# A change to a kernel

A Trainium2 kernel in raw Bass. Each change is traced through the code before it is run; then its result is given, and at the end why.

## The inputs

From the reference program:

~~~python
D_MODEL = 1024
BATCH = 1
SEQ = 128
DEPTH = 2
DEC_BATCH = 1
DEC_SEQ = 512
PAST_LEN = 128
GRID_W = 64
ML_HEADS = 4
ML_DH = D_MODEL // 8
ML_W = ML_HEADS * ML_DH
CHUNK = 128
DA_HEADS = 4
DA_DQK = D_MODEL // 16
DA_DV = 2 * DA_DQK
DA_QK_W = DA_HEADS * 2 * DA_DQK
DA_W = DA_HEADS * DA_DV
Q_BLOCK = 128
ROPE_BASE = 10000.0
ROPE_AX = DA_DQK // 2
RW_HEADS = 8
RW_N = 64
RW_W = RW_HEADS * RW_N
RW_LORA_W = 64
RW_LORA_A = 64
RW_LORA_G = 128
DECAY_SCALE = 0.6065306597
N_BRANCH = 3
BR_W = ML_W
N_EXPERTS = 16
CAPACITY = 2
EXPERT_FF = D_MODEL
EPS = 1e-6
ML_PROJ = 4 * ML_W + 4 * ML_HEADS
DA_PROJ = 2 * DA_QK_W + DA_W
RW_PROJ = 3 * RW_W + 2 * RW_LORA_W + 2 * RW_LORA_A + RW_LORA_G
GATE_PROJ = N_BRANCH * D_MODEL
PROJ_W = ML_PROJ + DA_PROJ + RW_PROJ + GATE_PROJ
kernel_name = 'hybrid_mlstm_diffattn_rwkv7_ec_diffusion_step'
~~~

The reference program's inputs, by name, type and shape:

~~~text
x_prompt: float32 [1, 128, 1024]
x_sample: float32 [1, 512, 1024]
cache_diff_k: float32 [1, 2, 4, 2, 128, 64]
cache_diff_v: float32 [1, 2, 4, 128, 128]
state_mlstm_C: float32 [1, 2, 2, 4, 128, 128]
state_mlstm_n: float32 [1, 2, 2, 4, 128]
state_mlstm_m: float32 [1, 2, 2, 4]
state_rwkv: float32 [1, 2, 2, 8, 64, 64]
c: float32 [1, 1024]
c_ctx: float32 [1024]
norm1_g: float32 [2, 1024]
norm2_g: float32 [2, 1024]
w_mod: float32 [2, 1024, 6144]
b_mod: float32 [2, 6144]
w_in: float32 [2, 1024, 8592]
ml_gate_b: float32 [2, 16]
ml_norm_g: float32 [2, 512]
da_qn_g: float32 [2, 64]
da_kn_g: float32 [2, 64]
da_lam_q: float32 [2, 2, 64]
da_lam_k: float32 [2, 2, 64]
da_subln_g: float32 [2, 128]
rw_mu: float32 [2, 1920]
rw_w0: float32 [2, 2, 512]
rw_w_up: float32 [2, 2, 64, 512]
rw_a0: float32 [2, 2, 512]
rw_a_up: float32 [2, 2, 64, 512]
rw_g_up: float32 [2, 128, 512]
rw_kk_s: float32 [2, 512]
rw_ka: float32 [2, 512]
rw_rk: float32 [2, 512]
rw_ln_g: float32 [2, 512]
w_branch: float32 [2, 3, 512, 1024]
w_out: float32 [2, 1024, 1024]
w_router: float32 [2, 1024, 16]
ex_w1: float32 [2, 16, 1024, 1024]
ex_w3: float32 [2, 16, 1024, 1024]
ex_w2: float32 [2, 16, 1024, 1024]
~~~

## The kernel

This version passes the check below. Parts that the changes do not touch are left out, as marked.

~~~python
from collections import namedtuple
from contextlib import ExitStack, contextmanager
import numpy as np
import concourse.bass as bass
from concourse import mybir
ALU = mybir.AluOpType
ACT = mybir.ActivationFunctionType
F32 = mybir.dt.float32
F32R = mybir.dt.float32r
U32 = mybir.dt.uint32
AX_X = mybir.AxisListType.X
P = 128
DEPTH = 2
D = 1024
KB = D // P
CTX, LAT = 128, 512
NT = (CTX + LAT) // P
TOK = CTX + LAT
HALF = TOK // 2
PAD = TOK + 4
H = 4
E = 16
DH = 128
ML_W = H * DH
GRID_W = 64
DQK = 64
RN = 64
# ... lines 28 to 30 left out
SLOTS = CAP_C + CAP_L
# ... lines 32 to 46 left out
COL = {}
# ... lines 48 to 50 left out
    COL[_name] = (_width, _width + _n)
# ... lines 52 to 102 left out
def stage(nc, *names):
    with ExitStack() as ctx:
        sems = [ctx.enter_context(nc.semaphore(n, num=STAGE_SEMS + i)) for i, n in enumerate(names)]
        yield namedtuple("Semaphores", names)(*sems)
        nc.all_engine_barrier(sems_to_clear=range(STAGE_SEMS, STAGE_SEMS + len(names)))
# ... lines 108 to 119 left out
def half(n):
    return slice(n * HALF, (n + 1) * HALF)
# ... lines 122 to 124 left out
        def _(sp):
            for n, (dst, src) in enumerate(pairs):
                sp.dma_start(dst, src).then_inc(st.loaded, 16)
            sp.wait_ge(st.loaded, 16 * len(pairs))
# ... lines 129 to 136 left out
        lane(nc.vector.scalar_tensor_tensor(out=s, in0=s, scalar=1.0, in1=gain, op0=ALU.add, op1=ALU.mult), wait=cond == 1)
# ... lines 138 to 146 left out
            def _(sp):
                for i in range(4):
                    sp.dma_start(w[:, 2 * i:2 * i + 2], g.ins["w_mod"][l, 0, :, 2 * i:2 * i + 2]).then_inc(loaded[i], 16)
                    if i == 0:
                        sp.dma_start(g.col[:], g.ins["col"][l]).then_inc(st.par_loaded, 16)
                        sp.dma_start(bias[:], g.ins["b_mod"][l, :, 0]).then_inc(st.bias_loaded, 16)
                for t in range(NT):
                    sp.dma_start(g.x[:, t], g.x_rows[tile(t), :]).then_inc(st.x_loaded, 16)
                sp.wait_ge(st.par_loaded, 16)
                sp.wait_ge(st.x_loaded, 16 * NT)
            @block.tensor
            def _(pe):
                for k in range(KB):
                    if k % 2 == 0:
                        pe.wait_ge(loaded[k // 2], 16)
                    for c in range(4):
                        m = nc.tensor.matmul(g.ps[32 * c:32 * c + 32, 0, :], g.cond_wide[:, k, :], w[:, k, c, :], start=k == 0, stop=k == KB - 1)
                m.then_inc(st.rows_ready, 1)
                pe.wait_ge(st.rows_taken, 1)
                for b in range(4):
                    m = nc.tensor.transpose(g.ps[:, 1, b * P:(b + 1) * P], rows[:, b * P:(b + 1) * P], g.c["ident"])
                m.then_inc(st.cols_ready, 1)
            @block.vector
            def _(dve):
                lane = Lane(dve, st.chain)
                dve.wait_ge(st.bias_loaded, 16)
                dve.wait_ge(st.rows_ready, 1)
                lane(nc.vector.tensor_tensor(rows[:], g.ps[:, 0, :], bias[:], ALU.add), st.rows_taken)
                dve.wait_ge(st.cols_ready, 1)
                for s in range(2):
                    lane(nc.vector.tensor_copy(mod_of(g, s), mod_columns(g, 1, s)), wait=s == 1)
                dve.wait_ge(st.par_loaded, 16)
                finish_scale(nc, g, lane, 0)
# ... lines 180 to 215 left out
            def _(pe):
                for t in range(NT):
                    pe.wait_ge(st.xn_ready, t + 1)
                    if t >= 4:
                        pe.wait_ge(st.low_taken, t - 3)
                        pe.wait_ge(st.high_taken, t - 3)
                    for k in range(KB):
                        m = nc.tensor.transpose(g.ps[:, 2 * (t % 4) + k // 4, (k % 4) * P:(k % 4 + 1) * P], xn[:, t, k * P:(k + 1) * P], g.c["ident"])
                    m.then_inc(st.xt_ready, 1)
# ... lines 225 to 255 left out
        def sb(name, shape):
            return mem.enter_context(nc.sbuf_tensor(name, shape, F32))
        w = sb("ml_gate_w", [P, KB, 32])
        pre = sb("ml_pre", [P, NT, 16])
        tmp = sb("ml_tmp", [P, 3, NT, 8])
# ... lines 261 to 266 left out
        mu = sb("ml_mu", [P, NT, 8])
# ... lines 268 to 300 left out
                def project(n):
                    if 2 <= n < 6:
                        pe.wait_ge(st.proj_taken, n - 1)
                    m = project_ml(nc, g, n, 4 + n % 2 if n < 6 else 6 + (n - 6) // 4)
                    if n < 6:
                        m.then_inc(st.proj_ready, 1)
                    elif n >= 9:
                        m.then_inc(st.v_ready, 1)
# ... lines 309 to 435 left out
        def sb(name, shape):
            return mem.enter_context(nc.sbuf_tensor(name, shape, F32))
# ... lines 438 to 487 left out
            def _(pool):
                p = nc.gpsimd
                p.memset(power[:], -0.5).then_inc(st.power_ready, 1)
                pool.wait_ge(st.power_ready, 1)
                for h in range(H):
                    pool.wait_ge(st.ss_ready, h + 1)
                    p.tensor_scalar(stat[:, 2], stat[:, 1], 1.0 / DH, EPS, ALU.mult, ALU.add).then_inc(st.mean_ready, 1)
                    pool.wait_ge(st.mean_ready, h + 1)
                    p.tensor_tensor(stat[:, 3], stat[:, 2], power[:], ALU.pow).then_inc(st.inv_ready, 1)
                    pool.wait_ge(st.inv_ready, h + 1)
# ... lines 498 to 626 left out
                def keys(h, signal):
                    lane(s.copy(kv[h % 2][:, 0:4, 0:DH], g.ps[:, 1, :].rearrange("p (t c) -> p t c", t=4)))
                    lane(s.copy(kv[h % 2][:, 4, 0:DH], g.ps[:, 3, 0:P]), signal)
# ... lines 630 to 776 left out
def attention_heads(nc, g, l):
    NK = NT + 1
    with ExitStack() as mem:
        def sb(name, shape):
            return mem.enter_context(nc.sbuf_tensor(name, shape, F32))
# ... lines 782 to 821 left out
            def _(act):
                act.wait_ge(st.sums_ready, 1)
                nc.scalar.activation(lam2[:, 2:4], lam2[:, 0:2], ACT.Exp).then_inc(st.exps_ready, 1)
        with stage(nc, "cache_k_loaded0", "cache_k_loaded1", "cache_v_loaded0", "cache_v_loaded1", "proj_ready", "v_ready", "ss_ready", "mean_ready", "inv_ready", "qk_ready",
# ... lines 826 to 828 left out
            keys = lambda T: P if T % NT == 0 else NT * P
            bank_of = lambda h, t: t if h == 0 else 7
            @block.sync
            def _(sp):
                for h in range(H):
                    if h >= 2:
                        sp.wait_ge(st.o_ready, NT * (h - 1))
                    sp.dma_start(kT[:, h % 2, TOK:TOK + P], g.ins["cache_k"][l, h]).then_inc(cache_k_loaded[h % 2], 16)
                    sp.dma_start(val[:, h % 2, NT], g.ins["cache_v"][l, h]).then_inc(cache_v_loaded[h % 2], 16)
# ... lines 838 to 849 stand in the diff
            def _(pool):
                p = nc.gpsimd
# ... lines 852 to 876 left out
            def _(pe):
                def project(h, t, part):
                    if part == 0:
                        if t == 0:
                            arrived = pe.snap(l * (16 * H) + h * 16 + 16)
                            pe.wait_ge(g.w_da_loaded, arrived)
# ... lines 883 to 888 left out
                    if part:
                        m.then_inc(st.proj_ready, 1)
# ... lines 891 to 906 left out
                def scores(T):
                    h, t = T // NT, T % NT
                    for m in range(2):
                        if T:
                            pe.wait_ge(st.prob_ready, 2 * (T - 1) + m + 1)
# ... lines 912 to 929 left out
                for T in range(H * NT):
# ... lines 931 to 947 left out
                    if h and t == 1:
                        pe.wait_ge(st.yT_taken, 2 * h)
# ... lines 950 to 955 stand in the diff
                            project(h + 1, 1, 1)
                        elif t + 1 < NT:
                            project(h + 1, t + 1, 1)
# ... lines 959 to 961 left out
                    if T:
                        pe.wait_ge(st.o_taken, T)
# ... lines 964 to 970 stand in the diff
                s = nc.scalar
                def values(h, t):
                    act.wait_ge(st.proj_ready, NT * h + t + 1)
# ... lines 974 to 976 left out
                    lane(s.copy(val[:, h % 2, t], g.ps[:, bank_of(h, t), 2 * P:3 * P]), wait=False)
# ... lines 978 to 1103 left out
def merge(nc, g, l):
    PIECES = 3 * KB
    with ExitStack() as mem:
        def sb(name, shape, dt=F32):
            return mem.enter_context(nc.sbuf_tensor(name, shape, dt))
# ... lines 1109 to 1115 left out
        part = sb("merge_part", [P, HALF])
# ... lines 1117 to 1127 left out
        with stage(nc, *[f"w{i}_loaded" for i in range(6)], "out0_loaded", "out1_loaded", "out2_loaded", "out3_loaded", "gate0_loaded", "gate1_loaded", "x_loaded",
# ... lines 1129 to 1187 left out
            def _(act):
                lane = Lane(act, st.act_chain)
                def highs(piece, q):
                    if q == 0:
                        act.wait_ge(loaded[piece % 6], 32 * (piece // 6 + 1))
                        if piece >= 2:
                            act.wait_ge(st.proj_ready, 2 * piece - 2)
# ... lines 1195 to 1197 left out
                for p in range(2):
                    for k in range(KB):
                        if p == 0 and k % 4 == 0:
                            highs(0, k // 4)
                        lane(nc.scalar.copy(hh[:, k, half(p)], g.hT[:, k, half(p)]), st.hh_ready, wait=k == KB - 1)
                for n in range(2 * PIECES):
# ... lines 1204 to 1207 left out
                    if n >= 2:
                        act.wait_ge(st.taken, n - 1)
                    lane(nc.scalar.activation(sg[:, n % 2], g.ps[:, 2 * (n % 4), 0:HALF], ACT.Sigmoid), st.sig_ready)
            @block.vector
            def _(dve):
# ... lines 1213 to 1218 left out
                for p in range(2):
                    for k in range(KB):
# ... lines 1221 to 1223 left out
                        lane(v.tensor_tensor(hl[:, k, half(p)], g.hT[:, k, half(p)], hh[:, k, half(p)], ALU.subtract), st.hl_ready, wait=k == KB - 1)
                for n in range(2 * PIECES):
# ... lines 1226 to 1231 left out
                    dve.wait_ge(st.proj_ready, n + 1)
# ... lines 1233 to 1249 left out
PHALF = PAD // 2
INNER = slice(1, PAD - 1)
PIECES = ((0, slice(0, CTX), slice(1, 1 + CTX)), (0, slice(CTX, HALF), slice(CTX + 3, HALF + 3)), (1, slice(0, HALF), slice(HALF + 3, TOK + 3)))
def shift_mix(nc, lane, z, s, out, mu_half, mu_rest, tmp, signal=None):
    v = nc.vector
# ... lines 1255 to 1329 stand in the diff
    who, tiles = (lambda c: chunk[c % NC][0]), (lambda c: chunk[c % NC][1:])
    hh = [slice(0, RN), slice(RN, P)]
    both_blocks = [(j, d, B) for j in range(2) for d in range(2) for B in range(2)]
    of = lambda slot, d: 2 * slot + d
    phalf = lambda p: slice(p * PHALF, (p + 1) * PHALF)
    VT, K, EP, R, BS, NORM, UPA, UPG, UPW, V = 0, 2, 4, 6, 8, 10, 12, 16, 18, 22
# ... lines 1336 to 1342 stand in the diff
    with ExitStack() as mem:
        def sb(name, shape):
            return mem.enter_context(nc.sbuf_tensor(name, shape, F32))
        w, z, src = g.w_rw, g.z, g.src
        up = sb("rw_up", [P, 2, 3, P])
        tmp = sb("rw_tmp", [P, PAD])
# ... lines 1349 to 1378 left out
        ysq = tmp[:, 0:TOK].rearrange("p (t c) -> p t c", t=NT)
        room = g.x[:].rearrange("p t d -> p (t d)")
        ac = room[:, 0:4 * P].rearrange("p (b j d t) -> p b j d t", b=2, j=2, d=2)
        bd = room[:, 4 * P:12 * P].rearrange("p (b j d q t) -> p b j d q t", b=2, j=2, d=2, q=2)
        states = room[:, 12 * P:26 * P]
        S0 = room[:, 12 * P:18 * P].rearrange("p (w d c) -> p w d c", w=3, d=2)
# ... lines 1385 to 1393 stand in the diff
                   "tok_ready", "tok_taken",
                   "sq2_ready", "sq2_taken", "sq2_eye_ready", "third_ready", "sq4_ready", "sq4_taken", "first3_taken", "upd_ready", "x_taken", "t_ready", "t_masked",
                   "scaled", "rhs_ready", "rhs_taken", "sk_ready", "sk_taken", "inc_ready", "mid_ready", "out_ready", "out_taken", "state_ready", "state_stored", "act_chain", "dve_chain") as st, nc.Block() as block:
            up_loaded, state_loaded = (st.up_loaded0, st.up_loaded1), (st.state_loaded0, st.state_loaded1)
            side_ready, side_taken = (st.side_ready0, st.side_ready1), (st.side_taken0, st.side_taken1)
# ... lines 1399 to 1406 left out
            def _(sp):
                sp.dma_start(up[:, 0], g.ins["w_up"][l, 0]).then_inc(up_loaded[0], 16)
                sp.wait_ge(st.zeroed, 2)
                for h in range(H):
                    if h >= 2:
                        sp.wait_ge(st.scaled, scaled_count(NC * (h - 2) + 1))
                    for j in range(2):
                        sp.dma_start(S[hh[j], h % 2, 1, :, hh[j]], g.ins["rw_state"][l, h, hh[j]]).then_inc(state_loaded[h % 2], 16)
                    if h + 1 < H:
                        if h:
                            sp.wait_ge(side_ready[1], before(h - 1, UPG + 1) + 1)
                        sp.dma_start(up[:, (h + 1) % 2], g.ins["w_up"][l, h + 1]).then_inc(up_loaded[(h + 1) % 2], 16)
                        sp.wait_ge(side_ready[1], before(h - 1, V + 1) + 1)
                        sp.dma_start(w[:], g.ins["w_rw"][l, h + 1]).then_inc(g.w_rw_loaded, 16)
                    sp.wait_ge(st.state_ready, h + 1)
                    for j in range(2):
                        sp.dma_start(g.outs["rw_state"][l, h, hh[j]], S[hh[j], h % 2, 0, :, hh[j]]).then_inc(st.state_stored, 16)
# ... lines 1424 to 1429 stand in the diff
            def _(pe):
                mm = nc.tensor.matmul
# ... lines 1432 to 1436 left out
                def project(h, i, q):
                    which, p = {K: (1, 0), K + 1: (1, 1), R: (0, 0), R + 1: (0, 1), V: (2, 0), V + 1: (2, 1)}[i]
                    bank = g.ps[:, 7 * (i % 2), 0:HALF]
# ... lines 1440 to 1446 stand in the diff
                    if q == 3:
                        m.then_inc(side_ready[i % 2], 1)
                def ups(h, i):
# ... lines 1450 to 1459 stand in the diff
                    pe.wait_ge(st.sq_ready, h + 2)
                    for i in (NORM, NORM + 1):
                        mm(side(h, i)[:, 0:PHALF], g.c["pair"], sq[:, phalf(i % 2)], start=True, stop=True).then_inc(side_ready[i % 2], 1)
                def bonus_sums(h):
                    pe.wait_ge(st.bonus_ready, h + 1)
                    for i in (BS, BS + 1):
                        mm(side(h, i)[:, 0:PHALF], g.c["pair"], bonus[:, phalf(i % 2)], start=True, stop=True).then_inc(side_ready[i % 2], 1)
                def values(h):
# ... lines 1468 to 1472 left out
                    nc.tensor.transpose(side(h, VT + 1)[:, 0:P], src[:, 3, pad_tile(4)], g.c["ident"]).then_inc(side_ready[1], 1)
# ... lines 1474 to 1594 left out
                def right_side(c, part):
# ... lines 1596 to 1611 left out
                    for d in (part, 1 - part)[::-1]:
                        B = turn(part, d)
# ... lines 1614 to 1616 left out
                def solve(c, part):
# ... lines 1618 to 1620 left out
                    for j in range(2):
                        for d in range(2):
                            B = turn(part, d)
                            m = mm(g.ps[B, 5, (2 + j) * RN:(3 + j) * RN], F[B, j, d], rhs[B, part, j], start=True, stop=True)
                    m.then_inc(st.sk_ready, 1)
                def increment(c, part):
# ... lines 1627 to 1631 left out
                    for q in (1, 0):
                        for j in range(2):
                            for d in range(2):
                                B = turn(part, d)
# ... lines 1636 to 1638 left out
                def output(c):
# ... lines 1640 to 1651 left out
                    def inside(d, j, B):
                        part = B ^ d
                        alone = n == 0 and part == 0
                        to = g.ps[hh[B], 5 + d, j * RN:(j + 1) * RN]
                        mm(to, ac[hh[B], c % 2, j, d], sk[hh[B], part, j], start=alone, stop=False)
                        return mm(to, bd[hh[B], c % 2, j, d, 1], vt[hh[B], h % 2, tiles(c)[d], hh[j]], start=False, stop=alone or j == 1)
                    order = [(d, j) for d in range(2) for j in range(2)]
                    inside(*order[0], 1)
                    for i in range(3):
# ... lines 1661 to 1676 stand in the diff
                for c in range(M):
                    h, n, ahead = c // NC, c % NC, c + 1 < M
# ... lines 1679 to 1725 left out
            def _(act):
# ... lines 1727 to 1731 left out
                def taken(h, i, instruction):
                    instruction.then_inc(side_taken[i % 2], 1)
                    act.wait_ge(side_taken[i % 2], before(h, i) + 1)
                def sigmoids(h, i):
                    for i in (i, i + 1):
                        which, p = i % 2 + (2 if i < UPG else 0), (i - (UPA if i < UPG else UPW)) // 2
                        act.wait_ge(st.prm_ready, h + 2)
                        if i < UPG and h >= 0:
                            act.wait_ge(st.keys_ready, h + 1)
                        if i > UPG and h >= 0:
                            act.wait_ge(st.rel_ready, NC * (h + 1))
                        dst = (lw if which < 2 else a)[:, which % 2, phalf(p)]
                        got = side(h, i)[:, 0:PHALF]
                        taken(h, i, s.activation(dst, got, ACT.Tanh, bias=prm[:, (h + 1) % 2, 18 + which:19 + which], scale=0.5))
                def take_z(h, i):
                    which, p = {K: (1, 0), K + 1: (1, 1), R: (0, 0), R + 1: (0, 1), V: (2, 0), V + 1: (2, 1)}[i]
                    got = side(h, i)
                    pieces = [(of_, to) for part, of_, to in PIECES if part == p]
                    for of_, to in pieces[:-1]:
# ... lines 1751 to 1756 stand in the diff
                        taken(h, i, s.activation(sq[:, phalf(i % 2)], got[:, 0:PHALF], ACT.Sqrt, bias=g.c["eps"][:, 1:2]))
                def gates(h):
# ... lines 1759 to 1771 left out
                def beside(h, n, gap):
                    more = h + 1 < H
                    if n == 0:
                        if gap == 2:
                            values(h)
                        if gap == 6 and more:
                            take_z(h, K)
# ... lines 1779 to 1784 stand in the diff
                            take_z(h, R)
                    if n == 2 and more:
                        if gap == 3:
                            take_z(h, R + 1)
# ... lines 1789 to 1831 left out
                def take_rhs(c, part):
                    act.wait_ge(st.rhs_ready, 2 * c + part + 1)
                    lane(s.copy(rhs[:, part].rearrange("p j c -> p (j c)"), g.ps[:, 5, 0:P]), st.rhs_taken)
                def take_sk(c, part):
                    act.wait_ge(st.sk_ready, 2 * c + part + 1)
# ... lines 1837 to 1848 stand in the diff
                for c in range(M):
                    h, n, ahead = c // NC, c % NC, c + 1 < M
# ... lines 1851 to 1879 left out
            def _(dve):
# ... lines 1881 to 1885 left out
                def taken(h, i, instruction):
# ... lines 1887 to 1895 left out
                    lane(v.tensor_scalar(q[:, 18:22], q[:, 0:4], 0.5, None, ALU.mult), st.prm_ready)
                def z_there(h, i):
# ... lines 1898 to 1903 stand in the diff
                        z_there(h, K + 1)
                    mix(h, 1)
                def square_k(h):
                    lane(v.tensor_scalar(tmp[:], src[:, 2], prm[:, h % 2, 4:5], None, ALU.mult))
                    lane(v.tensor_tensor(sq[:], tmp[:], tmp[:], ALU.mult), st.sq_ready)
                def inverse_norm(h, part):
                    z_there(h, NORM)
                    z_there(h, NORM + 1)
                    cols = slice(part * (PAD // 4), (part + 1) * (PAD // 4))
                    lane(v.reciprocal(sq[:, cols], sq[:, cols]))
# ... lines 1914 to 1917 left out
                def decays(h):
                    z_there(h, UPW + 2)
                    z_there(h, UPW + 3)
                    lane(v.tensor_scalar(lw[:], lw[:], -0.5 * DECAY_SCALE, -0.5 * DECAY_SCALE, ALU.mult, ALU.add))
                def keys(h, part):
                    if part == 0:
                        lane(v.scalar_tensor_tensor(out=kk, in0=src[:, 2], scalar=prm[:, h % 2, 4:5], in1=sq[:], op0=ALU.mult, op1=ALU.mult))
                    elif part < 3:
                        d = part - 1
                        lane(v.scalar_tensor_tensor(out=kb[:, d, 0], in0=kk, scalar=-1.0, in1=a[:, d], op0=ALU.mult, op1=ALU.mult))
                    elif part == 3:
                        lane(v.tensor_scalar(a[:], a[:], prm[:, h % 2, 5:6], prm[:, h % 2, 11:12], ALU.mult, ALU.add))
                    else:
                        d = part - 4
                        lane(v.tensor_tensor(kb[:, d, 1], a[:, d], src[:, 2], ALU.mult), st.keys_ready if d else None)
# ... lines 1933 to 1958 left out
                def finish(h):
                    if h == H - 1:
                        dve.wait_ge(side_taken[1], before(h, UPG + 1) + 1)
                    for i, lo, n, p0 in ((EP, P, 4 * P, P + 3), (EP + 1, 0, P, 1)):
                        got = side(h + 1, i)[:, 0:n]
                        dst = ysq.rearrange("p t c -> p (t c)")[:, lo:lo + n]
# ... lines 1965 to 2023 left out
                def factors(c):
# ... lines 2025 to 2027 left out
                    for d in range(2):
                        t = pad_tile(tiles(c)[d])
                        lane(v.tensor_tensor(ar[:, c % 3, d], src[:, 0:2, t], ex[:, d, 0:2], ALU.mult), wait=False)
# ... lines 2031 to 2072 left out
                def mid_state(c):
# ... lines 2074 to 2077 left out
                    for j in range(2):
                        to, got = S0[hh[j], 2, :, hh[j]], g.ps[hh[j], 5:7, 0:RN]
# ... lines 2080 to 2085 left out
                def end_state(c):
# ... lines 2087 to 2092 left out
                    for d in range(2):
                        for j in range(2):
                            to = S0[hh[j], (c + 1) % 2, d, hh[j]] if n else S[hh[j], h % 2, 0, d, hh[j]]
# ... lines 2096 to 2098 left out
                def take_output(c):
                    h, n = c // NC, c % NC
                    dve.wait_ge(st.out_ready, c + 1)
                    for d in range(2):
                        yt, got = y[:, h % 2, tiles(c)[d]], g.ps[:, 5 + d, 0:P]
                        if (d == 1) if n == 0 else (n > (NT - 1) // 2):
# ... lines 2105 to 2128 stand in the diff
                    h, n, ahead = c // NC, c % NC, c + 1 < M
                    second(c)
                    if ahead:
                        sums(c + 1)
# ... lines 2133 to 2162 left out
def route(nc, g, l):
    with ExitStack() as mem:
        def sb(name, shape, dt=F32):
            return mem.enter_context(nc.sbuf_tensor(name, shape, dt))
# ... lines 2167 to 2175 left out
        with stage(nc, "narrow_ready", "narrow_taken", "logit_ready", "sub_ready", "exp_ready", "aff_ready", "affT_ready", "top_ready", "topT_ready", "chain") as st, \
# ... lines 2177 to 2191 left out
            def _(act):
                act.wait_ge(st.narrow_ready, 1)
                nc.scalar.copy(parts[:, half(1)], g.ps[:, 5, 0:HALF]).then_inc(st.narrow_taken, 1)
                act.wait_ge(st.sub_ready, 1)
                nc.scalar.activation(aff[:], aff[:], ACT.Exp).then_inc(st.exp_ready, 1)
            @block.vector
            def _(dve):
# ... lines 2199 to 2201 left out
                lane(v.tensor_copy(parts[:, half(0)], g.ps[:, 4, 0:HALF]), st.narrow_taken, wait=False)
# ... lines 2203 to 2239 left out
def experts(nc, g, l):
    LAT, CON = slice(CAP_C, SLOTS), slice(0, 32)
    with ExitStack() as mem:
        def sb(name, shape, dt=F32):
            return mem.enter_context(nc.sbuf_tensor(name, shape, dt))
# ... lines 2245 to 2264 left out
        with stage(nc, "xT_ready", "xT_taken", "slot_used", "sig_ready", "h3l_ready", "hid_ready", "hTl_ready", "hTc_ready", "hT_taken",
                   "yl_ready", "y_taken", "act_chain", "dve_chain") as st, nc.Block() as block:
            @block.sync
            def _(sp):
                for e in range(E - 1):
                    for j in range(SL):
                        sp.wait_ge(st.slot_used, SL * e + j + 1)
                        sp.dma_start(w[:, j], g.ins["w_expert"][l * E + e + 1, j]).then_inc(loaded[j], 16)
# ... lines 2273 to 2292 left out
            def _(pe):
# ... lines 2294 to 2321 left out
                for e in range(E):
# ... lines 2323 to 2351 left out
                    pe.wait_ge(loaded[5], arrived)
# ... lines 2353 to 2357 left out
            def _(act):
                lane = Lane(act, st.act_chain)
                for e in range(E):
                    act.wait_ge(st.slot_used, SL * e + 2)
                    lane(nc.scalar.activation(sig_l[:], g.ps[:, H1L, :], ACT.Sigmoid), st.sig_ready)
                    lane(nc.scalar.activation(sig_c[:], g.ps[:, H1C, 0:256], ACT.Sigmoid), st.sig_ready)
                    act.wait_ge(st.hTl_ready, e + 1)
                    lane(nc.scalar.copy(hT_l[:].rearrange("p c n s -> p (c n s)"), g.ps[:, H1L, :]), st.hT_taken)
                    act.wait_ge(st.hTc_ready, e + 1)
                    lane(nc.scalar.copy(hT_c[:].rearrange("p c n s -> p (c n s)"), g.ps[:, H1C, 0:256]), st.hT_taken)
            @block.vector
            def _(dve):
                lane = Lane(dve, st.dve_chain)
                v = nc.vector
                def modulate_x(e):
                    for q in range(2):
                        ks = slice(4 * q, 4 * q + 4)
                        dve.wait_ge(st.xT_ready, 2 * e + q + 1)
                        src = g.ps[:, X0 + q, 0:4 * SLOTS].rearrange("p (k s) -> p k s", k=4)
# ... lines 2377 to 2407 left out
def hybrid_step(nc, ins, outs, gate_dram, xn_dram, x_rows):
    with ExitStack() as mem:
        def sb(name, shape, dt=F32):
            return mem.enter_context(nc.sbuf_tensor(name, shape, dt))
        g = Program()
        g.ins, g.outs = ins, outs
        g.gate_dram, g.xn_dram, g.x_rows = gate_dram, xn_dram, x_rows
        g.x = sb("x", [P, NT, D])
        g.hT = sb("hT", [P, KB, TOK])
# ... lines 2417 to 2421 left out
        g.col = sb("col", [P, COL_W])
        g.mod = sb("mod", [P, 4, KB, 2])
        g.ps = mem.enter_context(nc.psum_tensor("ps", [P, 8, 512], F32))
        g.expert_loaded = [mem.enter_context(nc.semaphore(f"expert_w{j}_loaded")) for j in range(6)]
# ... lines 2426 to 2431 stand in the diff
        with stage(nc, "loaded") as st:
            load_all(nc, st, [(g.x_rows[0:TOK, :], g.ins["x"]), (g.cond[:], g.ins["cond"]), (g.const[:], g.ins["const"])])
        with stage(nc, "sig_ready", "cleared", "silu_ready") as st, nc.Block() as block:
            @block.scalar
            def _(act):
                nc.scalar.activation(g.cond_sig[:], g.cond[:], ACT.Sigmoid).then_inc(st.sig_ready, 1)
            @block.vector
            def _(dve):
                nc.vector.memset(g.cond_wide[:], 0.0).then_inc(st.cleared, 1)
                dve.wait_ge(st.cleared, 1)
                dve.wait_ge(st.sig_ready, 1)
                nc.vector.tensor_tensor(g.cond_wide[:, :, 0:2], g.cond[:], g.cond_sig[:], ALU.mult).then_inc(st.silu_ready, 1)
                dve.wait_ge(st.silu_ready, 1)
# ... lines 2445 to 2448 left out
            def _(sp):
                sp.dma_start(g.outs["y"], g.x_rows[0:TOK, :]).then_inc(st.stored, 16)
                sp.wait_ge(st.stored, 16)
def layer(nc, g, l):
    modulation(nc, g, l)
    normalise(nc, g, l, 0)
    with nc.sbuf_tensor("yT", [P, 3 * H, TOK], F32) as g.yT:
        with nc.sbuf_tensor("w_rw", [P, KB, 3, P], F32) as g.w_rw:
            with nc.sbuf_tensor("w_ml", [P, KB, 4, P], F32) as g.w_ml, nc.sbuf_tensor("w_da", [P, KB, 3 * P], F32) as g.w_da, \
# ... lines 2458 to 2466 stand in the diff
            nc.sbuf_tensor("gate2_latent", [P, 512], F32) as g.gate_l, nc.sbuf_tensor("gate2_context", [P, 256], F32) as g.gate_c:
        normalise(nc, g, l, 1)
        experts(nc, g, l)
def laid_out(i):
# ... lines 2471 to 2476 left out
    L = DEPTH
# ... lines 2478 to 2480 left out
    mu = chan(f("rw_mu"))
# ... lines 2482 to 2484 left out
    col = {
# ... lines 2486 to 2509 left out
    ups = [f("rw_w_up").reshape(L, P, ML_W), f("rw_a_up").reshape(L, P, ML_W), f("rw_g_up")]
# ... lines 2511 to 2517 left out
    part = lambda w: kxn(w).reshape(L * E, 2, KB // 2, P, D).transpose(0, 1, 3, 2, 4)
    out["w_expert"] = np.concatenate([part(f(n)) for n in ("ex_w1", "ex_w3", "ex_w2")], 1)
    return {n: np.ascontiguousarray(out[n]) for n, _ in INPUTS}
def kernel(**inputs):
# ... lines 2522 to 2525 left out
    ins, outs = {}, {}
    for n, shape in INPUTS:
        assert arrays[n].shape == shape, (n, arrays[n].shape, shape)
        ins[n] = nc.dram_tensor("in_" + n, shape, F32, kind="ExternalInput").ap()
    for n, shape in OUTPUTS:
        outs[n] = nc.dram_tensor("out_" + n, shape, F32, kind="ExternalOutput").ap()
# ... lines 2532 to 2543 left out
~~~

## The check

Each version is built for the chip and then run in the instruction-level simulator with its race detector on. The run must end, and the outputs must be finite and agree with the reference within bounds. A version can fail by a data race, a semaphore race, a deadlock, NaN or inf, wrong values, a read of memory that it has not written, or a refusal by the build. The simulator fills memory that was never written with NaN and refuses most reads of bytes that still belong to an earlier tile.

## Change 1, to the kernel above

~~~diff
--- before.py
+++ after.py
@@ -838,12 +838,14 @@
                     sp.wait_ge(st.proj_ready, NT * (h + 1))
                     if h + 1 < H:
                         sp.dma_start(w[:], g.ins["w_da"][l, h + 1]).then_inc(g.w_da_loaded, 16)
-                    else:
-                        sp.dma_start(g.w_rw[:], g.ins["w_lora"][l]).then_inc(g.w_rw_loaded, 16)
                     sp.wait_ge(st.v_ready, NT * h + 1)
                     sp.dma_start(g.outs["v"][l, h], val[:, h % 2, 0]).then_inc(st.v_stored, 16)
                     sp.wait_ge(st.qk_ready, NT * h + 1)
                     sp.dma_start(g.outs["k"][l, h], qk[:, h % 2, 0, 2:4].rearrange("p m d -> p (m d)")).then_inc(st.k_stored, 16)
+                    if h == 0:
+                        sp.dma_start(g.w_rw[:], g.ins["w_rw"][l, 0]).then_inc(g.w_rw_loaded, 16)
+                        room = g.w_ml[:].rearrange("p k a b -> p (k a b)")[:, 0:KB * 3 * P].rearrange("p (k a b) -> p k a b", k=KB, a=3)
+                        sp.dma_start(room, g.ins["w_lora"][l]).then_inc(g.w_lora_loaded, 16)
                 sp.wait_ge(st.v_stored, 16 * H)
                 sp.wait_ge(st.k_stored, 16 * H)
             @block.gpsimd
@@ -950,6 +952,10 @@
                     for b in range(nb):
                         i = nc.tensor.transpose(g.ps[:, 4 + b // 4, (b % 4) * P:(b % 4 + 1) * P], prob[:, T % 2, 0, tile(b)], g.c["ident"])
                     i.then_inc(st.probT_ready, 1)
+                    if T + 1 == H * NT:
+                        pe.wait_ge(g.w_rw_loaded, pe.snap(l * (16 * H) + 16))
+                        pe.wait_ge(st.prob_ready, 2 * T + 2)
+                        early_keys(nc, g, 0, range(2))
                     if h + 1 < H:
                         if t == 0:
                             project(h + 1, 1, 0)
@@ -964,7 +970,10 @@
                     for b in range(nb):
                         i = nc.tensor.matmul(g.ps[:, 6, 0:P], probT[:, b], val[:, h % 2, 0 if t == 0 else b + 1], start=b == 0, stop=b == nb - 1)
                     i.then_inc(st.o_ready, 1)
+                early_keys(nc, g, 0, range(2, KB))
+                early_keys(nc, g, 1, range(3))
                 turn_back(H - 1)
+                early_keys(nc, g, 1, range(3, KB))
             @block.scalar
             def _(act):
                 lane = Lane(act, st.act_chain)
@@ -1255,75 +1264,9 @@
     lane(v.tensor_tensor(tmp[:, INNER], z[:, s, 0:PAD - 2], z[:, s, 2:PAD], ALU.add))
     lane(v.tensor_scalar(tmp[:, INNER], tmp[:, INNER], mu_half, None, ALU.mult))
     lane(v.scalar_tensor_tensor(out=out[:, INNER], in0=z[:, s, INNER], scalar=mu_rest, in1=tmp[:, INNER], op0=ALU.mult, op1=ALU.add), signal)
-def project_rkv(nc, g, pe, n, q, banks, ready, taken, arrived=None):
-    if q == 0:
-        if n == 0:
-            pe.wait_ge(g.w_rw_loaded, arrived)
-        if 2 <= n < 4:
-            pe.wait_ge(taken, n)
-    for k in range(4 * q, 4 * q + 4):
-        m = nc.tensor.matmul(g.ps[:, banks[n % 2], 0:HALF], g.w_rw[:, k, n // 2, :], g.hT[:, k, half(n % 2)], start=k == 0, stop=k == KB - 1)
-    if q == 1:
-        m.then_inc(ready, 1)
-def take_rkv(nc, g, act, lane, n, banks, ready, taken):
-    act.wait_ge(ready, n % 4 + 1)
-    for part, of, to in PIECES:
-        if part == n % 2:
-            lane(nc.scalar.copy(g.z[:, n // 2, to], g.ps[:, banks[part], of]), taken)
-def rwkv_lora(nc, g, l):
-    with ExitStack() as mem:
-        def sb(name, shape):
-            return mem.enter_context(nc.sbuf_tensor(name, shape, F32))
-        w = g.w_rw
-        z = sb("lora_z", [P, 3, PAD])
-        tmp = sb("lora_tmp", [P, PAD])
-        with stage(nc, "zero_ready", "rkv_zeroed", "proj_ready", "z_ready", "mixed", "rkv_ready", "rkv_taken", "mu_ready", "act_chain", "dve_chain") as st, nc.Block() as block:
-            @block.sync
-            def _(sp):
-                sp.wait_ge(st.proj_ready, 6)
-                sp.dma_start(w[:], g.ins["w_rw"][l, 0]).then_inc(g.w_rw_loaded, 16)
-            @block.gpsimd
-            def _(pool):
-                nc.gpsimd.memset(g.z[:], 0.0).then_inc(st.rkv_zeroed, 1)
-                nc.gpsimd.memset(g.src[:], 0.0).then_inc(st.rkv_zeroed, 1)
-            @block.tensor
-            def _(pe):
-                arrived = pe.snap(l * (16 * (H + 1)) + 16)
-                pe.wait_ge(g.w_rw_loaded, arrived)
-                for n in range(6):
-                    for k in range(KB):
-                        m = nc.tensor.matmul(g.ps[:, n, 0:HALF], w[:, k, n // 2, :], g.hT[:, k, half(n % 2)], start=k == 0, stop=k == KB - 1)
-                    m.then_inc(st.proj_ready, 1)
-                arrived = pe.snap(l * (16 * (H + 1)) + 32)
-                for n in range(4):
-                    for q in range(2):
-                        project_rkv(nc, g, pe, n, q, (6, 7), st.rkv_ready, st.rkv_taken, arrived)
-            @block.scalar
-            def _(act):
-                lane = Lane(act, st.act_chain)
-                act.wait_ge(st.zero_ready, 1)
-                for s in range(3):
-                    for part, src, dst in PIECES:
-                        act.wait_ge(st.proj_ready, 2 * s + part + 1)
-                        lane(nc.scalar.copy(z[:, s, dst], g.ps[:, 2 * s + part, src]), st.z_ready)
-                for s, f in ((0, ACT.Tanh), (2, ACT.Sigmoid)):
-                    act.wait_ge(st.mixed, s + 1)
-                    lane(nc.scalar.activation(g.loraT[:, s, INNER], g.loraT[:, s, INNER], f))
-                act.wait_ge(st.rkv_zeroed, 2)
-                for n in range(4):
-                    take_rkv(nc, g, act, lane, n, (6, 7), st.rkv_ready, st.rkv_taken)
-            @block.vector
-            def _(dve):
-                lane = Lane(dve, st.dve_chain)
-                v = nc.vector
-                lane(v.memset(z[:], 0.0))
-                lane(v.memset(g.loraT[:], 0.0), st.zero_ready)
-                mu = g.col[:, COL["mu_lora"][0]:COL["mu_lora"][1]]
-                lane(v.tensor_scalar(g.mu[:, 0], mu, 0.5, None, ALU.mult))
-                lane(v.tensor_scalar(g.mu[:, 1], mu, -1.0, 1.0, ALU.mult, ALU.add))
-                for s in range(3):
-                    dve.wait_ge(st.z_ready, 3 * (s + 1))
-                    shift_mix(nc, lane, z, s, g.loraT[:, s], g.mu[:, 0, s:s + 1], g.mu[:, 1, s:s + 1], tmp, st.mixed)
+def early_keys(nc, g, p, ks):
+    for k in ks:
+        nc.tensor.matmul(g.ps[:, 7 * p, 0:HALF], g.w_rw[:, k, 1, :], g.hT[:, k, half(p)], start=k == 0, stop=k == KB - 1)
 def rwkv_heads(nc, g, l):
     chunk = [(0, 0, 0)] + [(1, 1 + c, NT - 1 - c) for c in range(NT - 1)]
     NC, NL, M = len(chunk), len(LEVELS), H * len(chunk)
@@ -1336,7 +1279,7 @@
     MINE, LAST, NEXT = (0, 1, 8, 9, 16, 17), (4, 5), (2, 3, 6, 7, 10, 11, 12, 13, 14, 15, 18, 19, 20, 21, 22, 23)
     def uses(h):
         if h < 0:
-            return [12, 13, 14, 15, 10, 11, 18, 19, 20, 21, 22, 23]
+            return [10, 11, 18, 19, 20, 21, 6, 7, 12, 13, 14, 15, 22, 23]
         return [i for i in range(24) if (i in MINE and h < H) or (i in LAST and h > 0) or (i in NEXT and h + 1 < H)]
     def before(h, i):
         return sum(1 for p in range(-1, h) for u in uses(p) if u % 2 == i % 2) + sum(1 for u in uses(h)[:uses(h).index(i)] if u % 2 == i % 2)
@@ -1385,9 +1328,10 @@
         S = room[:, 18 * P:26 * P].rearrange("p (b w d c) -> p b w d c", b=2, w=2, d=2)
         S1 = room[:, 26 * P:28 * P].rearrange("p (d c) -> p d c", d=2)
         vt = room[:, 28 * P:38 * P].rearrange("p (b t c) -> p b t c", b=2, t=NT)
+        lora_z = [room[:, 0:PAD], room[:, 6 * P:6 * P + PAD], y[:].rearrange("p b t c -> p (b t c)")[:, 0:PAD]]
         turn = lambda part, d: hh[part ^ d]
         flat = lambda t: t.rearrange("p j s d t -> p (j s d t)")
-        with stage(nc, "up_loaded0", "up_loaded1", "state_loaded0", "state_loaded1", "zeroed", "side_ready0", "side_ready1", "side_taken0", "side_taken1",
+        with stage(nc, "lora_ready", "z_ready", "mixed", "lora_done", "early_taken", "pads", "up_loaded0", "up_loaded1", "state_loaded0", "state_loaded1", "zeroed", "side_ready0", "side_ready1", "side_taken0", "side_taken1",
                    "prm_ready", "sq_ready", "root_taken", "keys_ready", "v_mixed",
                    "bonus_ready", "ss_ready", "root_ready", "yn_ready", "head_done",
                    "rel_ready", "ex_ready", "factors_ready", "ac_ready", "ac_masked", "near_ready", "first_ready", "bd_ready", "bd_masked",
@@ -1424,6 +1368,13 @@
                 sp.wait_ge(st.state_stored, 32 * H)
             @block.gpsimd
             def _(pool):
+                ends = lambda t: t[:, :, 0:PAD:PAD - 1]
+                for t in (z, g.loraT, src):
+                    nc.gpsimd.memset(ends(t), 0.0).then_inc(st.pads, 1)
+                nc.gpsimd.memset(z[:, :, P + 1:P + 3], 0.0).then_inc(st.pads, 1)
+                for t in lora_z:
+                    nc.gpsimd.memset(t[:, 0:PAD:PAD - 1], 0.0).then_inc(st.pads, 1)
+                    nc.gpsimd.memset(t[:, P + 1:P + 3], 0.0).then_inc(st.pads, 1)
                 nc.gpsimd.memset(states, 0.0).then_inc(st.zeroed, 1)
                 nc.gpsimd.tensor_copy(Y[:].rearrange("p i q t -> p (i q) t"), g.c["eye"].unsqueeze(1).to_broadcast([P, 12, RN])).then_inc(st.zeroed, 1)
             @block.tensor
@@ -1440,7 +1391,7 @@
                     if q == 0:
                         side(h, i)
                         if i == K:
-                            arrived = pe.snap(l * (16 * (H + 1)) + 16 * (h + 3))
+                            arrived = pe.snap(l * (16 * H) + 16 * (h + 2))
                             pe.wait_ge(g.w_rw_loaded, arrived)
                     for k in (2 * q, 2 * q + 1):
                         m = mm(bank, w[:, k, which, :], g.hT[:, k, half(p)], start=k == 0, stop=k == KB - 1)
@@ -1450,10 +1401,20 @@
                     for i in (i, i + 1):
                         kind, p = int(i < UPG), (i - (UPA if i < UPG else UPW)) // 2
                         rows = hh[i % 2]
-                        if i == UPA:
+                        if h < 0 and i in (UPA, UPW):
+                            pe.wait_ge(st.mixed if i == UPA else st.lora_done, 2 if i == UPA else 1)
+                        if i == (UPW if h < 0 else UPA):
                             pe.wait_ge(up_loaded[(h + 1) % 2], 16 * ((h + 1) // 2 + 1))
                         mm(side(h, i)[:, 0:PHALF], up[rows, (h + 1) % 2, kind, :], g.loraT[rows, kind, phalf(p)], start=True, stop=True).then_inc(side_ready[i % 2], 1)
+                def lora(n):
+                    if n == 0:
+                        pe.wait_ge(g.w_lora_loaded, pe.snap(l * 16 + 16))
+                    for k in range(KB):
+                        m = mm(g.ps[:, 1 + n, 0:HALF], g.w_lora[:, k, n // 2, :], g.hT[:, k, half(n % 2)], start=k == 0, stop=k == KB - 1)
+                    m.then_inc(st.lora_ready, 1)
                 def up_gate(h):
+                    if h == 0:
+                        pe.wait_ge(st.lora_done, 2)
                     for i in (UPG, UPG + 1):
                         mm(side(h, i)[:, 0:PHALF], up[:, h % 2, 2, :], g.loraT[:, 2, phalf(i % 2)], start=True, stop=True).then_inc(side_ready[i % 2], 1)
                 def norm_sums(h):
@@ -1661,16 +1622,27 @@
                         inside(*order[i], 0)
                         inside(*order[i + 1], 1)
                     inside(*order[3], 0).then_inc(st.out_ready, 1)
-                ups(-1, UPA)
-                ups(-1, UPA + 2)
+                for n in range(4):
+                    lora(n)
+                pe.wait_ge(st.early_taken, 2)
                 norm_sums(-1)
                 ups(-1, UPW)
                 ups(-1, UPW + 2)
-                for p in range(2):
-                    for q in range(4):
-                        project(-1, V + p, q)
+                for q in range(4):
+                    project(-1, R, q)
+                for q in range(4):
+                    project(-1, R + 1, q)
+                ups(-1, UPA)
+                ups(-1, UPA + 2)
+                lora(4)
+                lora(5)
+                for q in range(4):
+                    project(-1, V, q)
+                pe.wait_ge(st.z_ready, 9)
                 for d in range(2):
                     pair_a(0, d)
+                for q in range(4):
+                    project(-1, V + 1, q)
                 for d in range(2):
                     pair_b(0, d)
                 token_major(0)
@@ -1751,6 +1723,10 @@
                         lane(s.copy(z[:, which, to], got[:, of_]))
                     of_, to = pieces[-1]
                     taken(h, i, s.copy(z[:, which, to], got[:, of_]))
+                def take_lora(which):
+                    for part, of_, to in PIECES:
+                        act.wait_ge(st.lora_ready, 2 * which + part + 1)
+                        lane(s.copy(lora_z[which][:, to], g.ps[:, 1 + 2 * which + part, of_]), st.z_ready)
                 def roots(h):
                     for i in (NORM, NORM + 1):
                         got = side(h, i)
@@ -1779,6 +1755,9 @@
                     if n == 1:
                         if gap == 0 and h:
                             group_root(h - 1)
+                        if gap == 0 and not h:
+                            act.wait_ge(st.mixed, 3)
+                            lane(s.activation(g.loraT[:, 2, INNER], g.loraT[:, 2, INNER], ACT.Sigmoid), st.lora_done)
                         if gap == 1 and more:
                             take_z(h, K + 1)
                         if gap == 8 and more:
@@ -1837,12 +1816,23 @@
                     if c:
                         act.wait_ge(st.out_ready, c)
                     lane(s.copy(sk[:, part].rearrange("p j c -> p (j c)"), g.ps[:, 5, P:2 * P]), st.sk_taken)
-                sigmoids(-1, UPA)
-                sigmoids(-1, UPA + 2)
+                for part in range(2):
+                    pieces = [(of_, to) for p, of_, to in PIECES if p == part]
+                    for i, (of_, to) in enumerate(pieces):
+                        lane(s.copy(z[:, 1, to], g.ps[:, 7 * part, of_]), st.early_taken if i + 1 == len(pieces) else None)
+                take_lora(0)
+                act.wait_ge(st.mixed, 1)
+                lane(s.activation(g.loraT[:, 0, INNER], g.loraT[:, 0, INNER], ACT.Tanh), st.lora_done)
+                take_lora(1)
                 roots(-1)
                 sigmoids(-1, UPW)
                 sigmoids(-1, UPW + 2)
+                take_z(-1, R)
+                take_z(-1, R + 1)
+                sigmoids(-1, UPA)
+                sigmoids(-1, UPA + 2)
                 exponents(0)
+                take_lora(2)
                 take_z(-1, V)
                 take_z(-1, V + 1)
                 token_major(0)
@@ -1898,6 +1888,12 @@
                     dve.wait_ge(side_taken[i % 2], before(h - 1, i) + 1)
                 def mix(h, s, signal=None):
                     shift_mix(nc, lane, z, s, src[:, 1 + s], prm[:, h % 2, 12 + s:13 + s], prm[:, h % 2, 15 + s:16 + s], tmp, signal)
+                def mix_lora(which):
+                    zl, out = lora_z[which], g.loraT[:, which]
+                    dve.wait_ge(st.z_ready, 3 * (which + 1))
+                    lane(v.tensor_tensor(tmp[:, INNER], zl[:, 0:PAD - 2], zl[:, 2:PAD], ALU.add))
+                    lane(v.tensor_scalar(tmp[:, INNER], tmp[:, INNER], g.mu[:, 0, which:which + 1], None, ALU.mult))
+                    lane(v.scalar_tensor_tensor(out=out[:, INNER], in0=zl[:, INNER], scalar=g.mu[:, 1, which:which + 1], in1=tmp[:, INNER], op0=ALU.mult, op1=ALU.add), st.mixed)
                 def mix_k(h):
                     if h:
                         z_there(h, K)
@@ -2105,24 +2101,33 @@
                             lane(v.tensor_tensor(yt, yt, got, ALU.add), st.out_taken)
                         else:
                             lane(v.tensor_copy(yt, got), st.out_taken)
+                mu = g.col[:, COL["mu_lora"][0]:COL["mu_lora"][1]]
+                lane(v.tensor_scalar(g.mu[:, 0], mu, 0.5, None, ALU.mult))
+                lane(v.tensor_scalar(g.mu[:, 1], mu, -1.0, 1.0, ALU.mult, ALU.add))
                 parameters(0)
+                dve.wait_ge(st.pads, 10)
+                dve.wait_ge(st.early_taken, 2)
                 mix(0, 1)
                 square_k(0)
+                mix_lora(0)
+                mix_lora(1)
+                for part in range(4):
+                    inverse_norm(0, part)
+                keys(0, 0)
+                decays(0)
+                sums(0)
+                z_there(0, R)
+                z_there(0, R + 1)
                 mix(0, 0)
                 rates(0)
-                for part in range(4):
-                    inverse_norm(0, part)
-                for part in range(3):
-                    keys(0, part)
-                decays(0)
-                sums(0)
-                for part in range(3, 6):
+                for part in range(1, 6):
                     keys(0, part)
                 factors(0)
                 mask_near(0)
                 mask_upper(0)
                 mask_first(0)
                 mask_b(0)
+                mix_lora(2)
                 mix_v(0)
                 dve.wait_ge(st.zeroed, 2)
                 for c in range(M):
@@ -2426,6 +2431,7 @@
         g.x_gathered = mem.enter_context(nc.semaphore("x_gathered"))
         g.w_ml_loaded = mem.enter_context(nc.semaphore("w_ml_loaded"))
         g.w_da_loaded = mem.enter_context(nc.semaphore("w_da_loaded"))
+        g.w_lora_loaded = mem.enter_context(nc.semaphore("w_lora_loaded"))
         g.w_rw_loaded = mem.enter_context(nc.semaphore("w_rw_loaded"))
         g.added_l = mem.enter_context(nc.semaphore("added_l"))
         g.added_c = mem.enter_context(nc.semaphore("added_c"))
@@ -2458,9 +2464,8 @@
                     nc.sbuf_tensor("ml_scalars", [P, 5, NT, 8], F32) as g.ml, nc.sbuf_tensor("ml_masked", [P, 2 * NT, H, P], F32) as g.mlr:
                 mlstm_heads(nc, g, l)
                 attention_heads(nc, g, l)
-            with nc.sbuf_tensor("loraT", [P, 3, PAD], F32) as g.loraT, nc.sbuf_tensor("rw_mu", [P, 2, 3], F32) as g.mu, \
+            with nc.sbuf_tensor("w_lora", [P, KB, 3, P], F32) as g.w_lora, nc.sbuf_tensor("loraT", [P, 3, PAD], F32) as g.loraT, nc.sbuf_tensor("rw_mu", [P, 2, 3], F32) as g.mu, \
                     nc.sbuf_tensor("rw_z", [P, 3, PAD], F32) as g.z, nc.sbuf_tensor("rw_src", [P, 4, PAD], F32) as g.src:
-                rwkv_lora(nc, g, l)
                 rwkv_heads(nc, g, l)
         merge(nc, g, l)
     with nc.sbuf_tensor("expert_w", [P, SL, KB // 2, D], F32) as g.w_exp, nc.sbuf_tensor("router_w", [P, KB, 32], F32) as g.w_router, \
~~~

### Trace

1. The hunks, in order.
 - attention sync: the `w_lora` load into `g.w_rw` goes. At h == 0 it loads `w_rw[l,0]` into `g.w_rw` and `w_lora` into the first KB*3*P words of `g.w_ml`, signalling `g.w_lora_loaded`.
 - attention PE: `early_keys` into banks 0 and 7.
 - `rwkv_lora`, `project_rkv` and `take_rkv` removed.
 - `uses(-1)` reordered, with 6 and 7 added.
 - `lora_z` views in `g.x` and `y`; six stage semaphores.
 - Pool pad memsets.
 - `project` count base 16*H.
 - PE `ups`, `lora` (banks 1 to 6), `up_gate`, and a new prologue.
 - ACT `take_lora`, gate sigmoid, and a new prologue.
 - DVE `mix_lora` and a new prologue.
 - global semaphore `w_lora_loaded`.
 - SBUF tensor `w_lora`, first in its `with`.

2. Do the counts on `g.w_rw_loaded` agree? Per layer there is one load in attention and three in `rwkv_heads` (`if h + 1 < H`), so 4*16 = 16*H. The attention wait is `l * (16 * H) + 16`. `project(h, K)` for h = 0 waits l*64+32, and for h = 2 waits l*64+64. These match the four loads. h = -1 no longer projects K, and PE has already waited for the first load in attention. `w_lora_loaded` gets 16 per layer and is waited at l*16+16.

3. Who writes `g.w_lora` before `lora(0)` reads it? The DMA writes `room`, the first 8*3*128 words of each `w_ml` row: 12288 of 16384 bytes. `w_ml` is the first tensor of its `with` directly above `w_rw`. That `with` closes, and `w_lora` is the first tensor opened above the same `w_rw`. With scoped allocation both start at the same address, and the flat order `k, a, b` equals `[P, KB, 3, P]`. `loraT` starts beyond the 12288 bytes, so the pad memsets and mixes miss a DMA still in flight. PE waits `w_lora_loaded` before reading. `w_ml` readers belong to mLSTM, whose stage ends in a barrier. The access rests on address equality, which the printed nesting supports; the allocator itself is not printed.

4. Can `early_keys` in bank 0 meet a score reader? At T = H*NT-1 it waits `prob_ready` at 2*T+2 = 40, the last value. `scores` itself reuses its banks on `prob_ready`, so this is the same release. Bank 0's group of k = 0,1 is interrupted by matmuls to banks 4 to 6; the Trainium skill's PSUM page says `first_mm` clears bits only in its own bank, so the sum survives.

5. Can bank 7 be held at `early_keys(g, 1, range(3))`? Head 3's projections use it, read by ACT in `values`. By then the last output matmul, which needs `val`, has been issued. The waits ahead of it and the banks of `turn_back` are among the left-out lines. The printed lines show no conflict.

6. Does the next stage see finished keys? The last matmuls carry no increment, but the stage ends with `nc.all_engine_barrier`. ACT then copies banks 0 and 7 into `z[:, 1]`. Part 0 has two pieces and part 1 one; only the last piece of each signals, so `early_taken` reaches 2. DVE waits 2 before `mix(0, 1)`, and PE waits 2 before `norm_sums(-1)` writes banks 0 and 7.

7. Are the pads covered now that whole memsets are gone? PAD = 644. Pieces write columns 1..128, 131..322 and 323..642. Left are 0, 643, 129 and 130. `0:644:643` names 0 and 643, and `P+1:P+3` names 129 and 130. `z` and each `lora_z` get all four. `loraT` and `src` get only the ends, because mixes write all of INNER. `square_k` reads all of `src[:, 2]`, whose ends are set. Increments are 3 + 1 + 3*2 = 10, as DVE waits. Pool and ACT bytes are disjoint. PE reads of `loraT` ends follow DVE's `mixed`, or ACT's `lora_done` after it.

8. Do the `lora_z` homes collide? Slot 0 is words 0..643 and slot 1 768..1411, both under `ac` and `bd`, which end at 1536. Pool's `states` memset starts at 1536, and the state DMAs lie above that. Any writer of `ac` or `bd` needs `pair_a(0)`, which PE issues after `z_ready` 9 and needs DVE's `factors(0)`, later than `mix_lora(0)` and `(1)`. Slot 2 is `y`; DVE's first `take_output` comes after `mix_lora(2)` on the same lane. Closed.

9. Does the side order agree? PE: 10,11; 18..21; 6,7; 12..15; 22; 23. ACT: roots, UPW, R, UPA, V. Both equal `uses(-1)`. For SP at h = 0, `before(-1, 23) + 1` = 7 odd uses (11,19,21,7,13,15,23), so `w` is overwritten only after V+1.

10. Is there a cycle? PE `norm_sums` waits `sq_ready`, which DVE gives before `mix_lora`. PE `ups(-1, UPW)` waits `lora_done` 1, after `mixed` 1, after `lora` 0,1. `inverse_norm` follows `roots`, and `decays` follows UPW. `sums(0)` then lets ACT's `exponents(0)` go; ahead of that, ACT needs R and UPA, which PE issues with `mixed` 2 already given. `take_lora(2)` gives `z_ready` 9, PE reaches `pair_a`, and `factors` needs `keys`, UPA and `exponents`, none of which needs V. ACT's `take_z(-1, V + 1)` needs PE past `pair_a(0)`, which is reachable. No cycle.

11. Could `up_gate(0)` block before the sigmoid? It waits `lora_done` 2, given at h = 0, n = 1, gap 0 after `mixed` 3, which precedes DVE's chunk loop. In `uses(0)` UPG follows R+1, taken at n == 2, so the sigmoid is earlier on ACT. Closed.

12. Are `a` and `up` guarded after the reorder? `up_loaded` is waited at UPW for h < 0, now the first up; UPA follows on the same engine. `keys(0, 1)` reads `a` after `rates(0)`, as before; its wait is in left-out lines. `keys(0, 0)` uses `src`, `sq` and `prm`, not `a`.

13. Are banks 1 to 6 free? `lora` 0..5 are the first writes there in the stage, and `pe.wait_ge(st.z_ready, 9)` covers all nine copies before `pair_a` reuses any. The new Pool memsets touch SBUF only.

14. Space grows by 12288 bytes in `rwkv_heads`; the total cannot be formed from the printed lines.

15. Forecast: no fault follows from the printed lines. The riskiest new access is PE's read of `g.w_lora`, filled under the name `w_ml`. It is closed by the `with` position and `pe.wait_ge(g.w_lora_loaded, ...)`. Remaining doubts are space and the banks of `turn_back`. A pass is expected.

Verdict before the run: it passes the check (chance of passing: 73 in 100).

### Result

The version read memory that it had not written, or went out of bounds.

~~~text
RuntimeError: Attempt to read data for sbuf tensor w_lora (id: 78) accessed memory that's potentially conflicting with
  - w_ml (line 2463, 
~~~

## Trying a fix

The message refuses a read of `w_lora` (id 78) over bytes still belonging to `w_ml`; line 2463 is where `w_ml` is opened, and the text is cut there. In attention, `room` takes KB*3*P = 3072 words of `g.w_ml`, and the `w_lora` DMA fills them under that owner. The scope closes, `w_lora` opens on those addresses, and `lora(0)` reads it with no write through its own tensor. Step 3 accepted address equality; `g.w_lora_loaded` orders the transfer but changes no owner. The change's `room` load is the fault. `w_lora` needs a load of its own after it opens, so the sync block of `rwkv_heads` issues it first. Holding `w_ml` open instead would keep 16384 bytes rather than 12288, against an unprinted total. `w_rw` stays open throughout, so its early load stands.

~~~diff
--- before.py
+++ after.py
@@ -845,6 +845,4 @@
                     if h == 0:
                         sp.dma_start(g.w_rw[:], g.ins["w_rw"][l, 0]).then_inc(g.w_rw_loaded, 16)
-                        room = g.w_ml[:].rearrange("p k a b -> p (k a b)")[:, 0:KB * 3 * P].rearrange("p (k a b) -> p k a b", k=KB, a=3)
-                        sp.dma_start(room, g.ins["w_lora"][l]).then_inc(g.w_lora_loaded, 16)
                 sp.wait_ge(st.v_stored, 16 * H)
                 sp.wait_ge(st.k_stored, 16 * H)
@@ -1350,4 +1348,5 @@
             @block.sync
             def _(sp):
+                sp.dma_start(g.w_lora[:], g.ins["w_lora"][l]).then_inc(g.w_lora_loaded, 16)
                 sp.dma_start(up[:, 0], g.ins["w_up"][l, 0]).then_inc(up_loaded[0], 16)
                 sp.wait_ge(st.zeroed, 2)
~~~

All 12288 bytes per partition are now written through `w_lora` before PE's wait passes, and earlier `w_ml` users lie behind stage barriers. The semaphore still gains 16 per layer, matching `l * 16 + 16`; SP issues the load before any wait, so no cycle arises, and space is unchanged. The cost is that this load no longer starts in attention. The remaining risk is a second fault in the reordered prologue, which the stopped run could not show. Chance of passing: 77 in 100.

The patched version passed the check.

The run confirms that one load through `w_lora`, issued after that tensor opens, cures the refused read; the patched version was not run on a chip. The other parts of the change stay. Given up is the start of this load in attention: `lora(0)`, first on PE in `rwkv_heads`, now waits for a load issued in its own stage. The printed code shows no other place with this slip.

## Why change 1 failed

The deciding rule is the check's own: it "refuses most reads of bytes that still belong to an earlier tile". A semaphore wait orders an access but does not change the owner. Before the change, the LoRA weights were loaded into `g.w_rw` and read as `w = g.w_rw`: one tensor, open across both stages.

A chip would likely be unharmed by the failing version: the view and the new tensor have the same flat order, and the read follows the full DMA increment. That rests on both tensors starting at one address, which the nesting suggests; not run on a chip. On that reading the patch meets the check's rule on ownership rather than a fault that a chip would meet.

The trace in hindsight. Step 3 went wrong. It closed with "The access rests on address equality, which the printed nesting supports", and so assumed that equal addresses make a legal read. The diff shows no write under the name `w_lora`, so the failure could be forecast from the printed check. Step 15 named this very access as the riskiest and closed it by the `with` position and the wait.

Two smaller slips do not bear on the result. In step 2, "h = -1 no longer projects K" is wrong: the old prologue did not project K for h = -1 either, as `project_rkv` did that work. In step 4, "banks 4 to 6" is too wide: between k = 1 and k = 2 of `early_keys` the printed lines write bank 6 only, since the loop's last transposes into banks 4 and 5 come before `early_keys`.

The sizes in steps 3 and 14 are right: 3072 and 4096 float32 words are 12288 and 16384 bytes per partition. Step 8's order for slots 0 and 1 holds, but the wait by which `pair_a(0)` needs `factors(0)` is not printed. The printed guard is PE's wait for `st.mixed` 2 in `ups(-1, UPA)`, which precedes `pair_a(0)`; DVE's own mask work comes after `mix_lora(0)` and `(1)`. The patched version passed with that order unchanged.

To carry over. When a change prefetches data into a tensor whose scope closes before the read, check that the read uses the tensor that was written. Equal addresses and a correct wait do not satisfy a checker that tracks which tensor owns the bytes.
